# A change to a kernel

A Trainium2 kernel in Tile. Each change is traced through the code before it is run; then its result is given, and at the end why.

## The inputs

From the reference program:

~~~python
D_MODEL = 1024
BATCH = 1
SEQ = 1024
DEPTH = 2
GRID_W = 64
CTX_LEN = 256
HEAD_DIM = 64
NORM_EPS = 1e-6
ATT_HEADS = 4
ATT_KV_HEADS = 2
ATT_GROUP = ATT_HEADS // ATT_KV_HEADS
ATT_WIDTH = ATT_HEADS * HEAD_DIM
WINDOW = 128
ATT_BLOCK = 128
ROPE_BASE = 10000.0
SSD_HEADS = 6
SSD_HEAD_DIM = 64
SSD_GROUPS = 2
SSD_STATE = 128
SSD_CHUNK = 128
SSD_CONV_W = 5
SSD_D_INNER = SSD_HEADS * SSD_HEAD_DIM
SSD_CONV_CH = SSD_D_INNER + 2 * SSD_GROUPS * SSD_STATE
DN_HEADS = 6
DN_HEAD_K = 64
DN_HEAD_V = 64
DN_CHUNK = 64
DN_CONV_W = 5
DN_D_K = DN_HEADS * DN_HEAD_K
DN_D_V = DN_HEADS * DN_HEAD_V
DN_CONV_CH = 2 * DN_D_K + DN_D_V
D_MIX = ATT_WIDTH + SSD_D_INNER + DN_D_V
D_FF = 4 * D_MODEL
IN_SIZES = (ATT_WIDTH, ATT_KV_HEADS * HEAD_DIM, ATT_KV_HEADS * HEAD_DIM,
            SSD_CONV_CH, SSD_D_INNER, 2 * SSD_HEADS,
            DN_CONV_CH, DN_D_V, 2 * DN_HEADS, 2 * DN_HEADS)
D_IN = sum(IN_SIZES)
kernel_name = 'hymba_ssd_swa_gdn_prefix_dit'
~~~

The reference program's inputs, by name, type and shape:

~~~text
x: float32 [1, 1024, 1024]
c: float32 [1, 1024]
ctx: float32 [1, 256, 1024]
c_ctx: float32 [1024]
w_ada: float32 [2, 1024, 6144]
b_ada: float32 [2, 6144]
norm_g: float32 [2, 4, 1024]
w_in: float32 [2, 1024, 3364]
w_out: float32 [2, 1024, 1024]
attn_sink: float32 [2, 4]
ssd_conv_w: float32 [2, 896, 5]
ssd_conv_b: float32 [2, 896]
ssd_A_log: float32 [2, 2, 6]
ssd_dt_bias: float32 [2, 2, 6]
ssd_D: float32 [2, 6]
ssd_norm_g: float32 [2, 384]
dn_conv_w: float32 [2, 1152, 5]
dn_A_log: float32 [2, 2, 6]
dn_dt_bias: float32 [2, 2, 6]
dn_norm_g: float32 [2, 64]
w_mlp1: float32 [2, 1024, 4096]
w_mlp2: float32 [2, 4096, 1024]
~~~

## The kernel

This version passes the check below. Parts that the changes do not touch are left out, as marked.

~~~python
from contextlib import ExitStack
import numpy as np
import concourse.bass as bass
import concourse.tile as tile
from concourse import mybir
from concourse._compat import with_exitstack
F32 = mybir.dt.float32
F32R = mybir.dt.float32r
BF16 = mybir.dt.bfloat16
AF = mybir.ActivationFunctionType
ALU = mybir.AluOpType
AX = mybir.AxisListType
MULT, ADD, SUB, MAX = ALU.mult, ALU.add, ALU.subtract, ALU.max
# ... lines 14 to 16 left out
T = LT + LC
# ... lines 18 to 21 left out
NU = T // 128
# ... lines 23 to 26 left out
CN = ("ident", "ones", "uinc", "linc", "ustr", "lstr", "uinc64", "linc64", "perm", "tri", "ustr64", "lstr64", "pair", "neg", "amp", "amn")
NF = 10
UB = ((0, 1, 2, 9, 3), (8, 4, 7, 5, 6))
UPOS = {u: (b, i) for b, us in enumerate(UB) for i, u in enumerate(us)}
def _consts():
# ... lines 32 to 36 left out
    c["ones"] = (p >= 0) & (f >= 0)
# ... lines 38 to 43 left out
    c["pair"] = same
# ... lines 45 to 66 left out
        ps = row if d < 32 else col
# ... lines 68 to 72 left out
def _fm(w, cols):
    w = w[:, :, cols]
    n = w.shape[2] // 128
    return np.ascontiguousarray(w.reshape(DEPTH, KB, 128, n, 128).transpose(0, 3, 2, 1, 4))
def _rows(v):
    return np.broadcast_to(v.reshape(DEPTH, 1, -1), (DEPTH, 128, int(np.prod(v.shape[1:]))))
def _prep(i):
# ... lines 80 to 107 left out
    o["prm"] = np.concatenate([_rows(f[n]) for n in (
# ... lines 109 to 114 left out
def rfirst(c):
    return 3 - c if c < 4 else 23 - c
@with_exitstack
def kernel_body(ctx: ExitStack, tc: tile.TileContext, a: dict, out: bass.AP, dbg=None):
    nc = tc.nc
    V, S, G, P = nc.vector, nc.scalar, nc.gpsimd, nc.tensor
    PSUM = bass.MemoryType.PSUM
    dram = ctx.enter_context(tc.tile_pool(name="dram", bufs=1, space=bass.MemoryType.DRAM))
    cp = ctx.enter_context(tc.tile_pool(name="cp", bufs=1))
    mp = ctx.enter_context(tc.tile_pool(name="mp", bufs=1))
# ... lines 125 to 127 left out
    C = {n: cst[:, i] for i, n in enumerate(CN[:NF])}
    identb = cp.tile([128, 128], BF16, name="identb")
    V.tensor_copy(out=identb, in_=C["ident"])
    CB, CR = {}, {}
    with tc.tile_pool(name="cs0", bufs=1) as c0:
# ... lines 133 to 138 left out
    pair = CR["pair"].bitcast(F32)
# ... lines 140 to 145 left out
    S.activation(out=sc, in_=sc, func=AF.Silu)
    wp = ctx.enter_context(tc.tile_pool(name="wp", bufs=3))
# ... lines 148 to 152 left out
        S.copy(out=wh, in_=raw)
        eng.tensor_tensor(out=wl, in0=raw, in1=wh.bitcast(F32), op=SUB)
        return [w.rearrange("p (a b) -> p a b", b=128) for w in (wh, wl)]
    def proj(src, pss, xs, eng):
        for g in range(2):
            wh, wl = split_w(src[:, 4 * g:4 * g + 4].rearrange("p a b -> p (a b)"), eng)
            for ci, ps in pss.items():
                n = CHUNKS[ci][1]
                for k in range(4):
                    for j, (w_, x_) in enumerate(((wh, xs[ci][0]), (wh, xs[ci][1]), (wl, xs[ci][0]))):
                        P.matmul(out=ps[:, :n], lhsT=w_[:, k], rhs=x_[:, 4 * g + k, :n],
# ... lines 164 to 171 left out
        V.tensor_scalar(out=ngt, in0=ngt, scalar1=-1.0, scalar2=None, op0=MULT)
        mods[l] = [mod, bt, ngt, {}, {}]
    def ada(l, g, ap_, pp, sbp=None):
        mod, bt, ngt, s1s, ggs = mods[l]
        ps = pp.tile([128, 512], F32, tag="aps", name="aps")
        for r in range(2):
            for k in range(KB):
                w = ap_.tile([128, 4, 256], F32, tag="aw", name="aw")
                nc.sync.dma_start(out=w, in_=a["wada"][l, g, r, k])
                for q in range(4):
                    P.matmul(out=ps[32 * q:32 * q + 32, 256 * r:256 * r + 256], lhsT=sc[:, k], rhs=w[:, q],
                             start=(k == 0), stop=(k == KB - 1), tile_position=(0, 32 * q))
        sb = sbp.tile([128, 512], F32, tag="t2", name="asb", bufs=8) if sbp else ap_.tile([128, 512], F32, tag="asb", name="asb", bufs=1)
        S.copy(out=sb, in_=ps)
        pt = pp.tile([128, 512], F32, tag="aps", name="apt")
        for m in range(4):
            P.transpose(out=pt[:, m * 128:(m + 1) * 128], in_=sb[:, m * 128:(m + 1) * 128], identity=C["ident"])
        for m in range(4):
            V.tensor_tensor(
# ... lines 191 to 193 left out
                op=ADD)
        if g in (0, 2):
            w_ = g // 2
            s1 = mp.tile([128, KB, 2], F32, tag=f"s1{w_}{l}", name=f"s1{w_}{l}")
            sl = (8, 32)[w_]
            V.scalar_tensor_tensor(out=s1, in0=mod[:, sl:sl + 8], scalar=1.0,
                                   in1=ngt[:, 2 * w_].unsqueeze(2).to_broadcast([128, KB, 2]), op0=ADD, op1=MULT)
# ... lines 201 to 208 left out
    def nrsqrt(ps, n, scale, pool, tag, tag2, **kw):
        y = pool.tile([128, 512], F32, tag=tag, name=tag, **kw)
        S.activation(out=y[:, :n], in_=ps[:, :n], func=AF.Abs_reciprocal_sqrt, scale=scale, bias=epst)
        h = pool.tile([128, 512], F32, tag=tag2, name=tag2, **kw)
        S.activation(out=h[:, :n], in_=y[:, :n], func=AF.Square, scale=float(np.sqrt(0.5 * scale)))
        V.scalar_tensor_tensor(out=h[:, :n], in0=ps[:, :n], scalar=EPS / scale, in1=h[:, :n], op0=ADD, op1=MULT)
        V.scalar_tensor_tensor(out=y[:, :n], in0=h[:, :n], scalar=1.5, in1=y[:, :n], op0=SUB, op1=MULT)
        return y
    def rstd_of(src, n, pool, pp):
        accs = []
        for half in range(2):
# ... lines 220 to 222 left out
            for b in range(4 * half + 1, 4 * half + 4):
                sq = pool.tile([128, 512], F32, tag="t2", name="nsq", bufs=8)
                S.activation(out=sq[:, :n], in_=src(b), func=AF.Square)
                eng.tensor_tensor(out=acc[:, :n], in0=acc[:, :n], in1=sq[:, :n], op=ADD)
            accs.append(acc)
        ps = pp.tile([128, 512], F32, tag="nps", name="nps")
        for j, acc in enumerate(accs):
            P.matmul(out=ps[:, :n], lhsT=C["ones"], rhs=acc[:, :n], start=(j == 0), stop=(j == 1))
        return nrsqrt(ps, n, 1.0 / D, pool, "t2", "t2", bufs=8)
    def prenorm(l, w, h, ci, hi, lo, pool, pp):
# ... lines 233 to 235 left out
        r = rstd_of(lambda b: h[:, b, :n], n, pool, pp)
        for b in range(KB):
# ... lines 238 to 240 left out
            V.scalar_tensor_tensor(out=lo[:, b, :n], in0=q[:, :n], scalar=sh[:, b, c:c + 1],
                                   in1=hi[:, b, :n].bitcast(F32), op0=ADD, op1=SUB)
    def postnorm(l, w, y, ci, hsrc, pool, pp):
# ... lines 244 to 246 left out
        r = rstd_of(lambda b: y[:, b, :n], n, pool, pp)
        for b in range(KB):
# ... lines 249 to 252 left out
            G.tensor_tensor(out=y[:, b, :n], in0=q[:, :n], in1=ht[:, :n], op=ADD)
    def mixer_params(l):
        t = mp.tile([128, 58], F32, tag="prm", name="prm")
        nc.sync.dma_start(out=t, in_=a["prm"][l])
# ... lines 257 to 265 left out
        S.activation(out=ae, in_=t[:, 24:48], func=AF.Exp)
        sk8 = mp.tile([128, 4], F32, tag="sk8", name="sk8")
        V.tensor_scalar(out=sk8, in0=t[:, 48:52], scalar1=8.0, scalar2=None, op0=MULT)
        return dict(dtb=t[:, 0:24], ae=ae, sink=t[:, 48:52], sk8=sk8, Dp=t[:, 52:58], cw=cw, cb=cb, sg=sg, dg=dg)
    def gates(l, ap_, pool, prm):
        raw = ap_
        x = pool.tile([128, NU, 24], F32, name="gx")
        V.tensor_tensor(out=x, in0=raw[:, :, 0:24], in1=prm["dtb"].unsqueeze(1).to_broadcast([128, NU, 24]), op=ADD)
        e = pool.tile([128, NU, 24], F32, name="ge")
        S.activation(out=e, in_=x, func=AF.Abs)
        S.activation(out=e, in_=e, func=AF.Exp, scale=-1.0)
        z = pool.tile([128, NU, 24], F32, name="gz")
        V.tensor_scalar(out=z, in0=e, scalar1=2.0, scalar2=None, op0=ADD)
        V.reciprocal(out=z, in_=z)
        V.tensor_tensor(out=z, in0=z, in1=e, op=MULT)
        w = pool.tile([128, NU, 24], F32, name="gw")
        V.tensor_tensor(out=w, in0=z, in1=z, op=MULT)
        V.tensor_scalar(out=e, in0=w, scalar1=2.0 / 17, scalar2=None, op0=MULT)
        for k in (15, 13, 11, 9, 7, 5, 3):
            V.scalar_tensor_tensor(out=e, in0=e, scalar=2.0 / k, in1=w, op0=ADD, op1=MULT)
        V.scalar_tensor_tensor(out=e, in0=e, scalar=2.0, in1=z, op0=ADD, op1=MULT)
        sp = mp.tile([128, NU, 24], F32, tag="sp", name="sp")
        V.scalar_tensor_tensor(out=sp, in0=x, scalar=0.0, in1=e, op0=MAX, op1=ADD)
        ag = mp.tile([128, NU, 24], F32, tag="ag", name="ag")
        V.scalar_tensor_tensor(out=ag, in0=sp, scalar=-1.0, in1=prm["ae"].unsqueeze(1).to_broadcast([128, NU, 24]), op0=MULT, op1=MULT)
        beta = mp.tile([128, NU, 12], F32, tag="beta", name="beta")
        S.activation(out=beta, in_=raw[:, :, 24:36], func=AF.Sigmoid)
        return sp, ag, beta
    def in_proj(l, hl, prm, R, es):
        last = l == DEPTH - 1
        ip = es.enter_context(tc.tile_pool(name=f"ip{l}", bufs=2))
        i1 = es.enter_context(tc.tile_pool(name=f"i1{l}", bufs=1))
        pp = es.enter_context(tc.tile_pool(name=f"ipp{l}", bufs=4, space=PSUM))
# ... lines 299 to 304 left out
        def block(bi, ctxs=True):
            cis = [ci for ci in range(3) if ctxs or ci]
            pss = {ci: pp.tile([128, 512], F32, tag="ps", name="ps") for ci in cis}
            proj(a["winf"][l, bi], pss, hl, G)
            return [CHUNKS[ci] + (pss[ci],) for ci in cis]
        def conv(bi, ctxs=True):
# ... lines 311 to 316 left out
            w = prm["cw"]
            bias = prm["cb"][:, bi - 9:bi - 8] if bi >= 9 else 0.0
            S.activation(out=acc[:, lo:hi], in_=u[:, lo:hi], func=AF.Identity, scale=w[:, bi, 0:1], bias=bias)
            for k in range(1, 5):
                V.scalar_tensor_tensor(out=acc[:, lo:hi], in0=u[:, lo + k:hi + k], scalar=w[:, bi, k:k + 1], in1=acc[:, lo:hi], op0=MULT, op1=ADD)
# ... lines 322 to 326 left out
        def to_tm(s, dst):
            for u0 in (0, 4, 8):
                n = min(4, NU - u0)
                ps = Q["p"].tile([128, 4, 128], F32, tag="pq", name="pq")
                for j in range(n):
                    P.transpose(out=ps[:, j], in_=s[:, (u0 + j) * 128:(u0 + j + 1) * 128], identity=C["ident"])
                st = ip.tile([128, 4, 128], F32, tag="st", name="st", bufs=1)
                S.copy(out=st[:, :n], in_=ps[:, :n])
                nc.sync.dma_start(out=dst(u0, n), in_=st[:, :n])
        def l2n(s, scale, tp):
            for t0, n in CHUNKS:
# ... lines 338 to 340 left out
                P.matmul(out=ps[:, :n], lhsT=pair, rhs=sq[:, :n], start=True, stop=True)
                r = nrsqrt(ps, n, 1.0, tp, "lsq", "lsq", bufs=4)
                V.scalar_tensor_tensor(out=s[:, t0:t0 + n], in0=s[:, t0:t0 + n], scalar=-scale, in1=r[:, :n], op0=MULT, op1=MULT)
        gr = R["gdn"]
# ... lines 345 to 350 left out
        def tok_major(gi, units, evac, tp):
# ... lines 352 to 358 left out
            for u in units:
                ci = 0 if u < 2 else (1 if u < 6 else 2)
                o = u * 128 - CHUNKS[ci][0]
                ps = pp.tile([128, 512], F32, tag="ps", name="pst")
                n = 0
                for k in range(KB):
                    for x_, w_ in ((0, wh), (1, wh), (0, wl)):
                        P.matmul(out=ps[:, :274], lhsT=hl[ci][x_][:, k, o:o + 128], rhs=w_[:, k],
# ... lines 367 to 369 left out
        def put_z(u, ps, c0, c1, o, tp):
            z = tp.tile([128, 274], F32, tag="zt", name="zt", bufs=2)
            S.activation(out=z[:, :c1 - c0], in_=ps[:, c0:c1], func=AF.Silu)
            nc.sync.dma_start(out=R["ssd"][u, :, 1152 + o:1152 + o + c1 - c0], in_=z[:, :c1 - c0])
        def first(extra):
            with ExitStack() as e1:
                tp = e1.enter_context(tc.tile_pool(name=f"tm{l}", bufs=1))
                Q["p"] = e1.enter_context(tc.tile_pool(name=f"ipa{l}", bufs=3, space=PSUM))
# ... lines 378 to 386 left out
                nc.sync.dma_start(out=R["attv"], in_=vst)
                sp, ag, beta = gates(l, raw, tp, prm)
# ... lines 389 to 405 left out
            return sp, ag, beta
        def open_rest(es2):
            Q["p"] = es2.enter_context(tc.tile_pool(name=f"ipb{l}", bufs=1, space=PSUM))
        def rest():
            sr = R["ssd"]
            for j in range(3):
                s = conv(9 + j)
                to_tm(s, lambda u0, n, j=j: sr[u0:u0 + n, :, 128 * j:128 * j + 128].rearrange("u p f -> p u f"))
            for j in range(2):
                s = conv(12 + j)
                to_tm(s, lambda u0, n, j=j: sr[u0:u0 + n, :, 384 + 128 * j:512 + 128 * j].rearrange("u p f -> p u f"))
                nc.sync.dma_start(out=sr[:, :, 640 + 128 * j:768 + 128 * j].rearrange("u p f -> p u f"),
                                  in_=s.rearrange("p (u f) -> p u f", f=128))
            for j in range(2):
                s = conv(14 + j, ctxs=not last)
                u0 = 2 if last else 0
                nc.sync.dma_start(out=sr[u0:, :, 896 + 128 * j:1024 + 128 * j].rearrange("u p f -> p u f"),
                                  in_=s.rearrange("p (u f) -> p u f", f=128)[:, u0:])
            for j in range(3):
                ctxs = j == 2 or not last
                dst = ip.tile([128, T], F32, tag="sil", name="atq")
                for t0, n, ps in block(16 + j, ctxs=ctxs):
                    if t0 < LC:
                        S.copy(out=dst[:, t0:t0 + n], in_=ps[:, :n])
                        continue
                    rope = ip.tile([128, 2, 512], F32, tag="acc", name="rope", bufs=1)
                    nc.sync.dma_start(out=rope, in_=a["rope"][:, :, t0 - LC:t0 - LC + n])
                    x = ip.tile([128, 512], F32, tag="rx", name="rx", bufs=1)
                    S.copy(out=x, in_=ps)
                    rt = Q["p"].tile([128, 512], F32, tag="pq", name="rt")
                    P.matmul(out=rt, lhsT=C["perm"], rhs=x, start=True, stop=True)
                    y = ip.tile([128, 512], F32, tag="ry", name="ry", bufs=1)
                    V.tensor_tensor(out=y, in0=rt, in1=rope[:, 1], op=MULT)
                    G.tensor_tensor(out=x, in0=x, in1=rope[:, 0], op=MULT)
                    G.tensor_tensor(out=dst[:, t0:t0 + n], in0=x, in1=y, op=ADD)
                if j < 2:
                    u0 = 2 if last else 0
                    nc.sync.dma_start(out=R["attq"][u0:, :, j].rearrange("u p f -> p u f"),
# ... lines 444 to 461 stand in the diff
        V.tensor_copy(out=gh, in_=g)
        gl = gp1.tile([128, NU, 2, 6], F32, name="gl")
        V.tensor_tensor(out=gl, in0=g, in1=gh.bitcast(F32), op=SUB)
        def seg(mask, d):
            ps = pp.tile([128, 512], F32, tag="pp", name="seg")
            lt = C[mask] if mask in C else CR[mask].bitcast(F32)
            P.matmul(out=ps[:, :60], lhsT=lt, rhs=g[:, :, d], start=True, stop=True)
            return ps[:, :60].rearrange("p (u h) -> p u h", h=6)
        beg = gp1.tile([128, 2, NU, 6], F32, name="beg")
        edec = gp1.tile([128, 2, NU, 6], F32, name="edec")
        nbeta = gp1.tile([128, 2, 2, 32], F32, name="nbeta")
        egl = mp.tile([128, 2 * NU, 6], F32, tag="egl", name="egl")
        V.memset(nbeta, 0.0)
        for d in range(2):
            t = seg(("uinc64", "linc64")[d], d)
            S.activation(out=beg[:, d], in_=t, func=AF.Exp)
# ... lines 478 to 493 stand in the diff
        bc = lambda x: x.unsqueeze(2).to_broadcast([128, 6, 64])
        tri = C["tri"].rearrange("p (d i) -> p d i", d=2)
        neg = CB["neg"].rearrange("p (d i) -> p d i", d=2)
        def put(d, u, o, t):
# ... lines 498 to 505 stand in the diff
            kq = gp2.tile([128, 6, 2, 64], F32, tag="kq", name="kq")
            nc.sync.dma_start(out=kq, in_=R["gdn"][u][:, 0:768].rearrange("p (h k t) -> p h k t", h=6, k=2))
            kks = []
            for hh in range(2):
                ps = pp.tile([128, 512], F32, tag="pp", name="kk")
                kk = ps[:, :384].rearrange("p (h x) -> p h x", h=3)
                for h3 in range(3):
                    for c in range(2):
                        cs = slice(64 * c, 64 * c + 64)
                        P.matmul(out=kk[cs, h3], lhsT=kq[cs, 3 * hh + h3, 0], rhs=kq[cs, 3 * hh + h3].rearrange("p k t -> p (k t)"),
                                 start=True, stop=True)
                kks.append(kk)
            for d in range(2):
                am = []
                for x in (gh.bitcast(F32), gl):
                    t = gp2.tile([128, 6, 64], F32R, tag="am", name="am", bufs=2)
                    G.tensor_tensor(out=t, in0=bc(x[:, u, d]), in1=tri[:, d].unsqueeze(1).to_broadcast([128, 6, 64]), op=MULT)
                    am.append(t)
                ps = pp.tile([128, 512], F32, tag="pp", name="gD")
                Dm = ps[:, :384].rearrange("p (h i) -> p h i", h=6)
                P.matmul(out=Dm, lhsT=identb, rhs=neg[:, d].unsqueeze(1).to_broadcast([128, 6, 64]), start=True, stop=False)
                for j in range(2):
                    P.matmul(out=Dm, lhsT=CR[("lstr64", "ustr64")[d]], rhs=am[j], start=False, stop=(j == 1))
                E = gp2.tile([128, 6, 64], F32, tag="E", name="E")
                S.activation(out=E, in_=Dm, func=AF.Exp)
                L = Ls[d]
                st = None
                if not skip:
                    st = gp2.tile([128, 3, 6, 64], F32, tag="st3", name="st2")
                for hh in range(2):
# ... lines 536 to 538 left out
                if not skip:
                    ps = pp.tile([128, 512], F32, tag="pp", name="eg")
                    eg_ = ps[:, :384].rearrange("p (h i) -> p h i", h=6)
                    for j in range(2):
                        P.matmul(out=eg_, lhsT=CR["pair"], rhs=am[j], start=(j == 0), stop=(j == 1))
                    eg = gp2.tile([128, 6, 64], F32, tag="E", name="eg")
                    S.activation(out=eg, in_=eg_, func=AF.Exp)
                    V.tensor_tensor(out=st[:, 1], in0=kq[:, :, 1], in1=eg, op=MULT)
                    put(d, u, 1152, st[:, 0:2].rearrange("p a h i -> p (a h i)"))
        def invert(d, b, L):
            A = gp2.tile([128, 32, 32], F32, tag="Ai", name="Ai", bufs=1)
            X = gp2.tile([128, 32, 32], F32, tag="Xi", name="Xi", bufs=1)
            B = gp2.tile([128, 32], F32, tag="Bi", name="Bi")
            tmp = gp2.tile([128, 256], F32, tag="ti", name="ti", bufs=1)
            qa, qb = (0, 1) if d == 0 else (1, 0)
            ca, cb = slice(32 * qa, 32 * qa + 32), slice(32 * qb, 32 * qb + 32)
            sas = [slice(64 * c + 32 * qa, 64 * c + 32 * qa + 32) for c in range(2)]
            sbs = [slice(64 * c + 32 * qb, 64 * c + 32 * qb + 32) for c in range(2)]
# ... lines 557 to 563 left out
            for k in (range(1, 31) if d == 0 else range(30, 0, -1)):
                rows = slice(k + 1, 32) if d == 0 else slice(0, k)
                cols = slice(0, k) if d == 0 else slice(k + 1, 32)
# ... lines 567 to 570 left out
                V.tensor_tensor(out=X[:, rows, cols], in0=X[:, rows, cols], in1=tt, op=ADD)
# ... lines 572 to 575 left out
            Xr = gp2.tile([128, 32, 32], F32, tag="Ai", name="Xr", bufs=1)
            V.transpose(out=Xr.rearrange("p n j -> p j n"), in_=X.rearrange("p i j -> p j i"))
            Q = gp2.tile([128, 32, 32], F32, tag="Xi", name="Q", bufs=1)
            for n0 in (0, 15):
                ps = pp.tile([128, 512], F32, tag="pp", name="gQ")
                q_ = ps[:, :480].rearrange("p (n j) -> p n j", j=32)
                for n in range(15):
                    for c in range(2):
                        P.matmul(out=q_[sbs[c], n], lhsT=L[sas[c], n0 + n, cb], rhs=Xr[sas[c], n0 + n], start=True, stop=True,
                                 tile_position=(sas[c].start, sbs[c].start))
# ... lines 586 to 588 left out
            for n0 in (0, 15):
                ps = pp.tile([128, 512], F32, tag="pp", name="gT")
                q_ = ps[:, :480].rearrange("p (n j) -> p n j", j=32)
                for n in range(15):
                    for c in range(2):
                        P.matmul(out=q_[sas[c], n], lhsT=Q[sbs[c], n0 + n], rhs=L[sbs[c], n0 + n, cb], start=True, stop=True,
                                 tile_position=(sbs[c].start, sas[c].start))
# ... lines 596 to 598 left out
        def finish(u, Ts):
            r = gp2.tile([128, 768], F32, tag="kq", name="grec")
            nc.sync.dma_start(out=r, in_=R["gdn"][u][:, 768:1536])
# ... lines 602 to 604 left out
            for d in range(2):
                T_ = Ts[d]
                bek = gp2.tile([128, 6, 64], F32, tag="be", name="bek")
                G.tensor_tensor(out=bek, in0=ktm, in1=bc(beg[:, d, u]), op=MULT)
                bv = gp2.tile([128, 6, 64], F32, tag="be", name="bv")
                G.tensor_tensor(out=bv, in0=vtm, in1=bc(bt[:, u, d]), op=MULT)
                st = gp2.tile([128, 3, 6, 64], F32, tag="st3", name="st3")
                G.tensor_tensor(out=st[:, 2], in0=ktm, in1=bc(edec[:, d, u]), op=MULT)
                ps = pp.tile([128, 512], F32, tag="pp", name="wT")
                w = ps[:, :384].rearrange("p (h i) -> p h i", h=6)
                for h in range(6):
                    for c in range(2):
                        cs = slice(64 * c, 64 * c + 64)
                        P.matmul(out=w[cs, h], lhsT=bek[cs, h], rhs=T_[cs, n0 + h], start=True, stop=True)
                S.mul(out=st[:, 1], in_=w, mul=-1.0)
                ps = pp.tile([128, 512], F32, tag="pp", name="gu")
                w = ps[:, :384].rearrange("p (h i) -> p h i", h=6)
                for h in range(6):
                    for c in range(2):
                        cs = slice(64 * c, 64 * c + 64)
                        P.matmul(out=w[cs, h], lhsT=T_[cs, n0 + h], rhs=bv[cs, h], start=True, stop=True)
                S.copy(out=st[:, 0], in_=w)
                put(d, u, 0, st.rearrange("p a h i -> p (a h i)"))
        Ls = {}
        def prep_all(b):
            for d in range(2):
                t = gp2.tile([128, 32, 64], F32, tag="Lb", name="Lb", bufs=4)
                G.memset(t[:, 30:32], 0.0)
                Ls[d, b] = t
            for u in UB[b]:
                prep(u, (Ls[0, b], Ls[1, b]))
        prep_all(0)
        invert(0, 0, Ls[0, 0])
        prep_all(1)
        invert(1, 0, Ls[1, 0])
        for u in UB[0]:
            finish(u, (Ls[0, 0], Ls[1, 0]))
        for d in range(2):
            invert(d, 1, Ls[d, 1])
        for u in UB[1]:
            finish(u, (Ls[0, 1], Ls[1, 1]))
# ... lines 646 to 654 stand in the diff
            S.activation(out=sq, in_=oacc[:, u], func=AF.Square)
            ss = gp2.tile([128, 6], F32, tag="oss", name="oss")
            V.tensor_reduce(out=ss, in_=sq, axis=AX.X, op=ADD)
            G.tensor_scalar(out=ss, in0=ss, scalar1=1.0 / 64, scalar2=EPS, op0=MULT, op1=ADD)
            G.tensor_tensor(out=ss, in0=ss, in1=mhalf, op=ALU.pow)
            V.tensor_tensor(out=sq, in0=oacc[:, u], in1=ss.unsqueeze(2).to_broadcast([128, 6, 64]), op=MULT)
            z = gp2.tile([128, 3, 128], F32, tag="oz", name="oz")
            nc.sync.dma_start(out=z, in_=R["zg"][:, :, u * 128:u * 128 + 128].rearrange("j p t -> p j t"))
            ps = gpc.tile([128, 512], F32, tag="ops", name="on")
            for j in range(3):
# ... lines 665 to 670 stand in the diff
            cs_ = (s, rfirst(s))
            skip = last and s < 4
# ... lines 673 to 679 stand in the diff
                for cs in halves:
                    P.matmul(out=vp[cs, h], lhsT=r[cs, 1, h], rhs=St[cs, h], start=True, stop=True)
            vn = gp2.tile([128, 6, 64], F32, tag="vn", name="vn")
            V.tensor_tensor(out=vn, in0=vp, in1=r[:, 0], op=ADD)
            nS = None
# ... lines 685 to 700 stand in the diff
                for h in range(6):
                    for cs in halves:
                        P.matmul(out=op_[cs, h], lhsT=r[cs, 4, h], rhs=St[cs, h], start=True, stop=False)
# ... lines 704 to 714 stand in the diff
                    finish(u)
    def ssd(l, sp, ag, R, prm, es):
# ... lines 717 to 723 stand in the diff
        def seg(mask, d):
            ps = pp.tile([128, 512], F32, tag="pp", name="sseg")
            P.matmul(out=ps[:, :60], lhsT=C[mask], rhs=a4[:, :, d], start=True, stop=True)
            return ps[:, :60].rearrange("p (u h) -> p u h", h=6)
        ea = s1.tile([128, 2, NU, 6], F32, name="ea")
        wst = s1.tile([128, 2, NU, 6], F32, name="wst")
        dec = s1.tile([128, 2, NU, 6], F32, name="dec")
        for d in range(2):
            S.activation(out=ea[:, d], in_=seg(("uinc", "linc")[d], d), func=AF.Exp)
            S.activation(out=wst[:, d], in_=seg(("lstr", "ustr")[d], d), func=AF.Exp)
            V.tensor_tensor(out=wst[:, d], in0=wst[:, d], in1=dt[:, :, d], op=MULT)
            S.activation(out=dec[:, d], in_=seg("ones", d), func=AF.Exp)
        bc = lambda x: x.unsqueeze(2).to_broadcast([128, 6, 64])
        Hr = s1.tile([128, NU, 6, 64], F32, name="Hr")
        V.memset(Hr[:, 1], 0.0)
        def state(d, u, xt, btm):
            xw = s2.tile([128, 6, 64], F32, tag="xw", name="xw")
            G.tensor_tensor(out=xw, in0=xt, in1=bc(wst[:, d, u]), op=MULT)
            ps = pp.tile([128, 512], F32, tag="pp", name="sst")
            for g_ in range(2):
                P.matmul(out=ps[:, g_ * 192:g_ * 192 + 192], lhsT=btm[:, g_], rhs=xw[:, 3 * g_:3 * g_ + 3], start=True, stop=True)
            return ps[:, :384].rearrange("p (h v) -> p h v", h=6)
        for o, u in enumerate(REV[:-1]):
            nu = REV[o + 1]
            r = s2.tile([128, 640], F32, tag="sr", name="sr1")
            nc.sync.dma_start(out=r, in_=R["ssd"][u][:, 0:640])
            st = state(1, u, r[:, 0:384].rearrange("p (h v) -> p h v", h=6), r[:, 384:640].rearrange("p (g n) -> p g n", g=2))
            t = s2.tile([128, 6, 64], F32, tag="std", name="std")
            G.tensor_tensor(out=t, in0=Hr[:, u], in1=bc(dec[:, 1, u]), op=MULT)
            V.tensor_tensor(out=Hr[:, nu], in0=st, in1=t, op=ADD)
# ... lines 754 to 756 left out
        for u in range(NU):
# ... lines 758 to 760 left out
            nc.sync.dma_start(out=r[:, :nrec], in_=R["ssd"][u][:, 0:nrec])
            xt = r[:, 0:384].rearrange("p (h v) -> p h v", h=6)
            btm = r[:, 384:640].rearrange("p (g n) -> p g n", g=2)
            if not skip:
                bfm = r[:, 640:896].rearrange("p (g n) -> p g n", g=2)
                cfm = r[:, 896:1152].rearrange("p (g n) -> p g n", g=2)
                ps = pp.tile([128, 512], F32, tag="pp", name="sG")
                for g_ in range(2):
                    P.matmul(out=ps[:, g_ * 128:g_ * 128 + 128], lhsT=bfm[:, g_], rhs=cfm[:, g_], start=True, stop=True)
                Gm = []
                for mk in ("uinc", "linc"):
                    gm = s2.tile([128, 2, 128], F32, tag="gm" + mk, name="gm" + mk)
                    V.tensor_tensor(out=gm, in0=ps[:, :256].rearrange("p (g i) -> p g i", g=2),
                                    in1=C[mk].unsqueeze(1).to_broadcast([128, 2, 128]), op=MULT)
                    Gm.append(gm)
                ams = []
                for d, mk in ((0, "uinc"), (1, "linc")):
                    am = s2.tile([128, 6, 128], F32, tag="sam", name="sam")
                    G.tensor_tensor(out=am, in0=a4[:, u, d].unsqueeze(2).to_broadcast([128, 6, 128]),
                                    in1=C[mk].unsqueeze(1).to_broadcast([128, 6, 128]), op=MULT)
                    ams.append(am)
                E = s2.tile([128, 6, 128], F32, tag="sE", name="sE", bufs=1)
                for hh in range(2):
                    ps = pp.tile([128, 512], F32, tag="pp", name="sD")
                    P.matmul(out=ps[:, :384], lhsT=C["lstr"], rhs=ams[0][:, 3 * hh:3 * hh + 3], start=True, stop=False)
                    P.matmul(out=ps[:, :384], lhsT=C["ustr"], rhs=ams[1][:, 3 * hh:3 * hh + 3], start=False, stop=True)
                    S.activation(out=E[:, 3 * hh:3 * hh + 3], in_=ps[:, :384].rearrange("p (h i) -> p h i", h=3), func=AF.Exp)
                yps = pp.tile([128, 512], F32, tag="pp", name="sy")
# ... lines 789 to 797 left out
                for h in range(6):
                    for d in range(2):
                        P.matmul(out=yps[:, h * 64:h * 64 + 64], lhsT=M[d][:, h // 3, h % 3], rhs=xd[d][:, h], start=(d == 0), stop=(d == 1))
                y = s2.tile([128, 6, 64], F32, tag="sy", name="sy")
                G.tensor_tensor(out=y, in0=xt, in1=bc(prm["Dp"]), op=MULT)
                V.tensor_tensor(out=y, in0=y, in1=yps[:, :384].rearrange("p (h v) -> p h v", h=6), op=ADD)
                for d, H in ((0, Hf), (1, Hr[:, u])):
                    ps = pp.tile([128, 512], F32, tag="pp", name="sof")
                    for g_ in range(2):
                        P.matmul(out=ps[:, g_ * 192:g_ * 192 + 192], lhsT=cfm[:, g_], rhs=H[:, 3 * g_:3 * g_ + 3], start=True, stop=True)
                    yo = s2.tile([128, 6, 64], F32, tag="syo", name="syo")
                    V.tensor_tensor(out=yo, in0=ps[:, :384].rearrange("p (h v) -> p h v", h=6), in1=bc(ea[:, d, u]), op=MULT)
                    G.tensor_tensor(out=y, in0=y, in1=yo, op=ADD)
# ... lines 811 to 815 left out
                G.tensor_scalar(out=ssq[:, u], in0=ssq[:, u], scalar1=1.0 / 192, scalar2=EPS, op0=MULT, op1=ADD)
# ... lines 817 to 819 left out
                ps = pp.tile([128, 512], F32, tag="pp", name="syT")
                for j in range(3):
                    P.transpose(out=ps[:, j * 128:j * 128 + 128], in_=gy.rearrange("p g x -> p (g x)")[:, j * 128:j * 128 + 128], identity=C["ident"])
                m = s2.tile([128, 3, 128], F32, tag="smx", name="smx")
                V.tensor_tensor(out=m, in0=ps[:, :384].rearrange("p (j t) -> p j t", j=3), in1=prm["sg"].unsqueeze(2).to_broadcast([128, 3, 128]), op=MULT)
                nc.sync.dma_start(out=R["mix"][2:5, :, u * 128:u * 128 + 128].rearrange("j p t -> p j t"), in_=m)
            if u < NU - 1:
# ... lines 827 to 830 left out
                V.tensor_tensor(out=nH, in0=st, in1=t, op=ADD)
                Hf = nH
    def att(l, R, prm, es):
        last = l == DEPTH - 1
        a2 = es.enter_context(tc.tile_pool(name=f"at2{l}", bufs=2))
        pp = es.enter_context(tc.tile_pool(name=f"atp{l}", bufs=3, space=PSUM))
        a1 = es.enter_context(tc.tile_pool(name=f"at1{l}", bufs=1))
        kf = a1.tile([128, T], F32, name="attk")
        nc.sync.dma_start(out=kf, in_=R["attk"])
        vt = a1.tile([128, NU, 128], F32, name="attv")
        nc.sync.dma_start(out=vt, in_=R["attv"])
        for u in range(2 if last else 0, NU):
            q = a2.tile([128, 2, 128], F32, tag="aq", name="aq")
            nc.sync.dma_start(out=q, in_=R["attq"][u])
# ... lines 845 to 877 left out
            for h in range(4):
                gq, ga = h // 2, h % 2
                hs = slice(64 * gq, 64 * gq + 64)
                pss = []
                for b in range(nb):
                    ps = pp.tile([128, 512], F32, tag="pp", name="asc")
# ... lines 884 to 886 left out
                    for x in todo:
                        if x[0] == "s":
                            _, _, c0, s0, n = x
                            P.matmul(out=ps[:, c0:c0 + n], lhsT=q[hs, ga], rhs=kf[hs, s0:s0 + n], start=(c0 == 0),
                                     stop=not any(y[0] == "m" for y in todo), skip_group_check=True)
                        else:
                            _, _, c0, nm, o0, n = x
                            P.matmul(out=ps[:, c0:c0 + n], lhsT=identb, rhs=CB[nm][:, o0:o0 + n], start=False, stop=True, skip_group_check=True)
# ... lines 895 to 897 left out
                V.tensor_scalar(out=nm4[:, h:h + 1], in0=mx[:, h, 0:1], scalar1=prm["sk8"][:, h:h + 1], scalar2=-0.125, op0=MAX, op1=MULT)
                for b in range(nb):
                    S.activation(out=Pm[:, h, b * cb:(b + 1) * cb], in_=pss[b][:, :cb], func=AF.Exp, scale=0.125, bias=nm4[:, h:h + 1],
                                 accum_out=sm[:, h, b:b + 1])
            V.tensor_tensor(out=es4, in0=prm["sink"], in1=nm4, op=ADD)
            S.activation(out=es4, in_=es4, func=AF.Exp)
            for b in range(nb):
                V.tensor_tensor(out=es4, in0=es4, in1=sm[:, :, b], op=ADD)
            V.reciprocal(out=es4, in_=es4)
            ops = pp.tile([128, 512], F32, tag="pp", name="aop")
            nkb = nk // 128
            for h in range(4):
                PT = a2.tile([128, 5, 128], F32, tag="aPT", name="aPT", bufs=1)
                for s0 in range(0, nkb, 4):
                    n = min(4, nkb - s0)
                    ps = pp.tile([128, 512], F32, tag="pp", name="apT")
                    for j in range(n):
                        P.transpose(out=ps[:, j * 128:j * 128 + 128], in_=Pm[:, h, (s0 + j) * 128:(s0 + j) * 128 + 128], identity=C["ident"])
                    S.copy(out=PT[:, s0:s0 + n], in_=ps[:, :n * 128].rearrange("p (s q) -> p s q", q=128))
                for j in range(nkb):
                    P.matmul(out=ops[:, h * 64:h * 64 + 64], lhsT=PT[:, j], rhs=vt[:, vts[j], 64 * (h // 2):64 * (h // 2) + 64],
# ... lines 919 to 921 left out
            ps = pp.tile([128, 512], F32, tag="pp", name="aoT")
            for j in range(2):
                P.transpose(out=ps[:, j * 128:j * 128 + 128], in_=o.rearrange("p h d -> p (h d)")[:, j * 128:j * 128 + 128], identity=C["ident"])
            m = a2.tile([128, 2, 128], F32, tag="amix", name="amix")
            S.copy(out=m, in_=ps[:, :256].rearrange("p (j t) -> p j t", j=2))
            nc.sync.dma_start(out=R["mix"][0:2, :, u * 128:u * 128 + 128].rearrange("j p t -> p j t"), in_=m)
# ... lines 928 to 932 left out
    R = []
    for l in range(DEPTH):
        R.append(dict(
            gdn=dram.tile([NU, 128, 1536], F32, name=f"rg{l}"),
            step=dram.tile([2 * NU, 128, 1920], F32, name=f"rt{l}"),
            ssd=dram.tile([NU, 128, 1536], F32, name=f"rs{l}"),
            attq=dram.tile([NU, 128, 2, 128], F32, name=f"rq{l}"),
            attk=dram.tile([128, T], F32, name=f"rk{l}"),
            attv=dram.tile([128, NU, 128], F32, name=f"rv{l}"),
            zg=dram.tile([3, 128, T], F32, name=f"rz{l}"),
            mix=dram.tile([KB, 128, T], F32, name=f"rm{l}")))
    HL = {}
    def hilo(ci):
        n = CHUNKS[ci][1]
        return [HL["p"].tile([128, KB, n], F32R, tag=f"t{n}", name=f"t{x}{n}", bufs=4 if n == 512 else 2) for x in "hl"]
    hls = ExitStack()
    HL["p"] = hls.enter_context(tc.tile_pool(name="hl0", bufs=1))
    for l in range(DEPTH):
        ada_init(l)
    ahl = {}
    with tc.tile_pool(name="n0", bufs=2) as npool, tc.tile_pool(name="n0p", bufs=2, space=PSUM) as npp, \
            tc.tile_pool(name="adaw", bufs=5) as ap_, tc.tile_pool(name="adap", bufs=2, space=PSUM) as app:
        hs = {}
        for ci, (t0, n) in enumerate(CHUNKS):
            if ci == 2:
                ada(0, 0, ap_, app)
            h = npool.tile([128, KB, n], F32, tag=f"h{n}", name="h0", bufs=n // 256)
            nc.sync.dma_start(out=h, in_=a["hT"][:, :, t0:t0 + n].rearrange("k p t -> p k t"))
            hs[ci] = h
        for ci in range(3):
            ahl[ci] = hilo(ci)
            prenorm(0, 0, hs[ci], ci, ahl[ci][0], ahl[ci][1], npool, npp)
    for l in range(DEPTH):
# ... lines 966 to 986 stand in the diff
                    nc.sync.dma_start(out=dbg[f"{k}{l}"][:, :, 256 * l:], in_=r[k][:, :, 256 * l:])
        hls = ExitStack()
        HL["p"] = hls.enter_context(tc.tile_pool(name=f"hl{l + 1}", bufs=1))
        mhl = {}
        passes = [[1], [2]] if last else [[0, 1], [2]]
        with ExitStack() as es:
            hp = es.enter_context(tc.tile_pool(name=f"mh{l}", bufs=5))
            rp = es.enter_context(tc.tile_pool(name=f"mr{l}", bufs=2))
            yp = es.enter_context(tc.tile_pool(name=f"my{l}", bufs=1))
            pp = es.enter_context(tc.tile_pool(name=f"mpx{l}", bufs=3, space=PSUM))
            py = es.enter_context(tc.tile_pool(name=f"mpy{l}", bufs=3, space=PSUM))
            npp = es.enter_context(tc.tile_pool(name=f"mnp{l}", bufs=1, space=PSUM))
            def new_y(ci):
                n = CHUNKS[ci][1]
                return yp.tile([128, KB, n], F32, tag=f"y{n}", name="y", bufs=n // 256)
            def load_mix(ci):
                t0, n = CHUNKS[ci]
                mh = hilo(ci)
                for k in (2, 3, 4, 5, 6, 7, 0, 1):
                    t = rp.tile([128, 512], F32, tag="t2", name="mxr", bufs=8)
                    nc.sync.dma_start(out=t[:, :n], in_=r["mix"][k, :, t0:t0 + n])
                    S.copy(out=mh[0][:, k], in_=t[:, :n])
                    V.tensor_tensor(out=mh[1][:, k], in0=t[:, :n], in1=mh[0][:, k].bitcast(F32), op=SUB)
                return mh
            mx = {ci: load_mix(ci) for ci in passes[0]}
            for pi, ps_ in enumerate(passes):
                ys = {ci: new_y(ci) for ci in ps_}
                for m in range(KB):
                    pss = {ci: pp.tile([128, 512], F32, tag="pu", name="po") for ci in ps_}
                    proj(a["wout"][l, m], pss, mx, V)
                    for ci in ps_:
# ... lines 1018 to 1027 left out
            if not last:
                ap_ = es.enter_context(tc.tile_pool(name=f"adawm{l}", bufs=2))
                app = es.enter_context(tc.tile_pool(name=f"adapm{l}", bufs=1, space=PSUM))
            for pi, ps_ in enumerate(passes):
                ys = {ci: new_y(ci) for ci in ps_}
                hid = {}
                def up(blk):
                    pss = {ci: pp.tile([128, 512], F32, tag="pu", name="pu") for ci in ps_}
# ... lines 1036 to 1047 left out
                def down(g):
                    for m in range(KB):
                        wh, wl = split_w(a["w2"][l, g, m].rearrange("p k f -> p (k f)"), V)
                        for ci in ps_:
# ... lines 1052 to 1054 left out
                            for k in range(4):
                                hh, hl = hid[4 * g + k, ci]
                                for w_, x_ in ((wh, hh), (wh, hl), (wl, hh)):
                                    P.matmul(out=ps[:, :n], lhsT=w_[:, k], rhs=x_, start=(i == 0), stop=(i == 11))
# ... lines 1059 to 1061 left out
                            else:
                                V.tensor_tensor(out=ys[ci][:, m], in0=ps[:, :n], in1=ys[ci][:, m], op=ADD)
# ... lines 1064 to 1073 left out
                for ci in ps_:
# ... lines 1075 to 1078 left out
                    else:
                        nc.sync.dma_start(out=hd[l + 1][:, :, t0:t0 + n].rearrange("k p t -> p k t"), in_=ys[ci])
                        ahl[ci] = hilo(ci)
                        prenorm(l + 1, 0, ys[ci], ci, ahl[ci][0], ahl[ci][1], rp, npp)
    hls.close()
# ... lines 1084 to 1086 left out
def kernel(**inputs):
# ... lines 1088 to 1091 left out
    for name, v in _prep(inputs).items():
        arrays[f"in_{name}_dram"] = v
        aps[name] = nc.dram_tensor(f"in_{name}_dram", v.shape, mybir.dt.from_np(v.dtype), kind="ExternalInput").ap()
# ... lines 1095 to 1099 left out
~~~

## The check

Each version is built for the chip and then run in the instruction-level simulator with its race detector on. The run must end, and the outputs must be finite and agree with the reference within bounds. A version can fail by a data race, a semaphore race, a deadlock, NaN or inf, wrong values, a read of memory that it has not written, or a refusal by the build. The simulator fills memory that was never written with NaN and refuses most reads of bytes that still belong to an earlier tile. Tile gives a tile its slot at its first write; tiles of one tag take their slots in the order in which the code first writes them, while other ready work may be reordered; a deadlock over slots is found when the kernel is built.

## Change 1, to the kernel above

~~~diff
--- before.py
+++ after.py
@@ -444,18 +444,19 @@
                                       in_=dst.rearrange("p (u f) -> p u f", f=128)[:, u0:])
                 else:
                     nc.sync.dma_start(out=R["attk"], in_=dst)
+        def gate_z():
             for j in range(3):
                 s = ip.tile([128, T], F32, tag="sil", name="zg")
                 for t0, n, ps in block(19 + j, ctxs=not last):
                     S.activation(out=s[:, t0:t0 + n], in_=ps[:, :n], func=AF.Silu)
                 t0 = LC if last else 0
                 nc.sync.dma_start(out=R["zg"][j, :, t0:], in_=s[:, t0:])
-        return first, open_rest, rest
+        return first, open_rest, rest, gate_z
     def gdn_local(l, ag, beta, R, es):
         last = l == DEPTH - 1
-        gp1 = es.enter_context(tc.tile_pool(name=f"gp1{l}", bufs=1))
-        gp2 = es.enter_context(tc.tile_pool(name=f"gp2{l}", bufs=2))
-        pp = es.enter_context(tc.tile_pool(name=f"gpp{l}", bufs=3, space=PSUM))
+        gp1 = es.enter_context(tc.tile_pool(name=f"gp1{l}", bufs=1, side="right"))
+        gp2 = es.enter_context(tc.tile_pool(name=f"gp2{l}", bufs=2, side="right"))
+        pp = es.enter_context(tc.tile_pool(name=f"gpp{l}", bufs=3, space=PSUM, side="right"))
         g = ag.rearrange("p u (w d h) -> p u w d h", w=2, d=2)[:, :, 1]
         bt = beta.rearrange("p u (d h) -> p u d h", d=2)
         gh = gp1.tile([128, NU, 2, 6], F32R, name="gh")
@@ -478,16 +479,18 @@
             V.tensor_tensor(out=beg[:, d], in0=beg[:, d], in1=bt[:, :, d], op=MULT)
             t = seg(("lstr64", "ustr64")[d], d)
             S.activation(out=edec[:, d], in_=t, func=AF.Exp)
-            t = seg("pair", d)
-            et = gp1.tile([128, NU, 6], F32, tag="et", name="et")
-            S.activation(out=et, in_=t, func=AF.Exp)
+            hs = slice(64 * d, 64 * d + 64)
             for hf in range(2):
-                sl = slice(64 * hf, 64 * hf + 64)
+                ps = pp.tile([128, 512], F32, tag="pp", name="seg")
+                P.matmul(out=ps[:, :60], lhsT=C["ones"][64 * hf:64 * hf + 64], rhs=g[64 * hf:64 * hf + 64, :, d], start=True, stop=True)
+                t = ps[hs, :60].rearrange("p (u h) -> p u h", h=6)
                 if d == 0:
-                    V.tensor_copy(out=egl[sl, hf:2 * NU:2], in_=et[sl])
+                    S.activation(out=egl[hs, hf:2 * NU:2], in_=t, func=AF.Exp)
                 else:
+                    et = gp1.tile([128, NU, 6], F32, tag="et", name="et")
+                    S.activation(out=et[hs], in_=t, func=AF.Exp)
                     for u in range(NU):
-                        V.tensor_copy(out=egl[sl, rfirst(2 * u + hf)], in_=et[sl, u])
+                        V.tensor_copy(out=egl[hs, rfirst(2 * u + hf)], in_=et[hs, u])
             for u in range(NU):
                 b, i = UPOS[u]
                 V.tensor_scalar(out=nbeta[:, d, b, i * 6:i * 6 + 6], in0=bt[:, u, d], scalar1=-1.0, scalar2=None, op0=MULT)
@@ -498,8 +501,7 @@
             for c in range(2):
                 ch = 2 * u + c
                 s_ = ch if d == 0 else rfirst(ch)
-                cs = slice(64 * c, 64 * c + 64)
-                nc.sync.dma_start(out=R["step"][s_, cs, o:o + t.shape[1]], in_=t[cs])
+                nc.sync.dma_start(out=R["step"][s_, 64 * d:64 * d + 64, o:o + t.shape[1]], in_=t[64 * c:64 * c + 64])
         def prep(u, Ls):
             skip = last and u < 2
             i = UPOS[u][1]
@@ -646,9 +648,9 @@
         return egl
     def gdn_scan(l, egl, R, prm, es):
         last = l == DEPTH - 1
-        gp1 = es.enter_context(tc.tile_pool(name=f"gc1{l}", bufs=1))
-        gp2 = es.enter_context(tc.tile_pool(name=f"gc2{l}", bufs=2))
-        gpc = es.enter_context(tc.tile_pool(name=f"gpc{l}", bufs=1, space=PSUM))
+        gp1 = es.enter_context(tc.tile_pool(name=f"gc1{l}", bufs=1, side="right"))
+        gp2 = es.enter_context(tc.tile_pool(name=f"gc2{l}", bufs=2, side="right"))
+        gpc = es.enter_context(tc.tile_pool(name=f"gpc{l}", bufs=1, space=PSUM, side="right"))
         oacc = gp1.tile([128, NU, 6, 64], F32, name="oacc")
         def finish(u):
             sq = gp2.tile([128, 6, 64], F32, tag="osq", name="osq")
@@ -665,6 +667,7 @@
                 P.transpose(out=ps[:, j * 128:j * 128 + 128], in_=sq.rearrange("p h v -> p (h v)")[:, j * 128:j * 128 + 128], identity=C["ident"])
             V.scalar_tensor_tensor(out=z, in0=ps[:, :384].rearrange("p (j t) -> p j t", j=3), scalar=prm["dg"][:, 0:1], in1=z, op0=MULT, op1=MULT)
             nc.sync.dma_start(out=R["mix"][5:8, :, u * 128:u * 128 + 128].rearrange("j p t -> p j t"), in_=z)
+        halves = (slice(0, 64), slice(64, 128))
         St = gp2.tile([128, 6, 64], F32, tag="St", name="St", bufs=3)
         V.memset(St, 0.0)
         for s in range(2 * NU):
@@ -673,7 +676,6 @@
             nr = 3 if skip else 5
             r = gp2.tile([128, 5, 6, 64], F32, tag="stp", name="stp", bufs=3)
             nc.sync.dma_start(out=r[:, :nr], in_=R["step"][s][:, :nr * 384].rearrange("p (a h i) -> p a h i", a=nr, h=6))
-            halves = [slice(64 * (ch % 2), 64 * (ch % 2) + 64) for ch in cs_]
             vps = gpc.tile([128, 512], F32, tag="vps", name="vps")
             vp = vps[:, :384].rearrange("p (h v) -> p h v", h=6)
             for h in range(6):
@@ -685,16 +687,13 @@
             if s < 2 * NU - 1:
                 sd = gp2.tile([128, 6, 64], F32, tag="sd", name="sd")
                 G.tensor_tensor(out=sd, in0=St, in1=egl[:, s].unsqueeze(2).to_broadcast([128, 6, 64]), op=MULT)
-                sps = gpc.tile([128, 512], F32, tag="sps", name="sps")
+                sps = gpc.tile([128, 512], F32, tag="vps", name="sps")
                 sp_ = sps[:, :384].rearrange("p (h v) -> p h v", h=6)
                 for h in range(6):
                     for cs in halves:
-                        P.matmul(out=sp_[64 - cs.start:128 - cs.start, h], lhsT=r[cs, 2, h], rhs=vn[cs, h], start=True, stop=True,
-                                 tile_position=(cs.start, 64 - cs.start))
+                        P.matmul(out=sp_[cs, h], lhsT=r[cs, 2, h], rhs=vn[cs, h], start=True, stop=True)
                 nS = gp2.tile([128, 6, 64], F32, tag="St", name="St", bufs=3)
-                for cs in halves:
-                    ns = slice(64 - cs.start, 128 - cs.start)
-                    V.tensor_tensor(out=nS[ns], in0=sp_[ns], in1=sd[cs], op=ADD)
+                V.tensor_tensor(out=nS, in0=sp_, in1=sd, op=ADD)
             if not skip:
                 ops = gpc.tile([128, 512], F32, tag="ops", name="ops")
                 op_ = ops[:, :384].rearrange("p (h v) -> p h v", h=6)
@@ -704,11 +703,12 @@
                     for cs in halves:
                         P.matmul(out=op_[cs, h], lhsT=r[cs, 3, h], rhs=vn[cs, h], start=False, stop=True)
                 for d, (ch, cs) in enumerate(zip(cs_, halves)):
-                    dst = oacc[cs, ch // 2]
+                    q = 64 * (ch % 2)
+                    dst = oacc[q:q + 64, ch // 2]
                     if (ch < rfirst(ch)) == (d == 0):
                         S.copy(out=dst, in_=op_[cs])
                     else:
-                        V.tensor_tensor(out=dst, in0=dst, in1=op_[cs], op=ADD)
+                        V.tensor_tensor(out=dst, in0=op_[cs], in1=dst, op=ADD)
             St = nS
             for u in range(2 if last else 0, NU):
                 if max(2 * u + 1, rfirst(2 * u), rfirst(2 * u + 1)) == s:
@@ -717,7 +717,7 @@
         last = l == DEPTH - 1
         s1 = es.enter_context(tc.tile_pool(name=f"sd1{l}", bufs=1))
         s2 = es.enter_context(tc.tile_pool(name=f"sd2{l}", bufs=2))
-        pp = es.enter_context(tc.tile_pool(name=f"spp{l}", bufs=2, space=PSUM))
+        pp = es.enter_context(tc.tile_pool(name=f"spp{l}", bufs=3, space=PSUM))
         aw = ag[:, :, 0:12]
         dt = sp[:, :, 0:12].rearrange("p u (d h) -> p u d h", d=2)
         a4 = aw.rearrange("p u (d h) -> p u d h", d=2)
@@ -966,21 +966,30 @@
         last = l == DEPTH - 1
         r = R[l]
         prm = mixer_params(l)
+        es_scan = ExitStack()
         with ExitStack() as e2:
-            first, open_rest, rest = in_proj(l, ahl, prm, r, e2)
+            first, open_rest, rest, gate_z = in_proj(l, ahl, prm, r, e2)
             def extra(es_):
                 ap_ = es_.enter_context(tc.tile_pool(name=f"adaw{l}", bufs=3))
                 app = es_.enter_context(tc.tile_pool(name=f"adap{l}", bufs=1, space=PSUM))
                 return lambda g_: ada(l, g_, ap_, app)
             sp, ag, beta = first(extra)
             open_rest(e2)
-            egl = gdn_local(l, ag, beta, r, e2)
-            rest()
+            with ExitStack() as e3:
+                egl = gdn_local(l, ag, beta, r, e3)
+                rest()
+            p0 = tc.cur_priority
+            tc.cur_priority = p0 + 3000
+            gate_z()
+            p1 = tc.cur_priority
+            tc.cur_priority = p0
+            gdn_scan(l, egl, r, prm, es_scan)
+            tc.cur_priority = p1
         hls.close()
         with ExitStack() as e2:
-            gdn_scan(l, egl, r, prm, e2)
             ssd(l, sp, ag, r, prm, e2)
             att(l, r, prm, e2)
+        es_scan.close()
         if dbg is not None:
             for k in ("mix",):
                 if f"{k}{l}" in dbg:
~~~

### Trace

1. The hunks in order.
 - `in_proj`: the loop that writes `R["zg"]` becomes `gate_z()`; tags `sil`, `ps` and the `wp` weights.
 - `gdn_local`: pools `gp1`, `gp2`, `gpp` get `side="right"`.
 - `egl`: the `pair` sums become two K=64 matmuls with `C["ones"]`; partitions are now chosen by direction `d`; `et` is made per half.
 - `put`: the DRAM half of `R["step"]` is `64*d` instead of `64*c`.
 - `gdn_scan`: its pools go to the right; `halves` is constant; `sps` takes tag `vps`; the cross-half matmul and the split add disappear; `oacc` writes shift partitions.
 - `ssd`: `spp` goes from 2 to 3 banks.
 - Driver: `e3` holds the local pools, `es_scan` the scan pools; `cur_priority` is raised by 3000 for `gate_z`, and the scan is emitted before `hls.close()`.

2. Order of zg. The reader is `finish`: `nc.sync.dma_start(out=z, in_=R["zg"][:, :, u * 128:...])`. The writer is `nc.sync.dma_start(out=R["zg"][j, :, t0:], in_=s[:, t0:])` in `gate_z()`. `gate_z()` stands before `gdn_scan(...)` in the code, so the read is recorded after its writer and carries a dependency, whatever the priorities. In the last layer zg is written from token `LC`=256, and `finish` runs for u from 2, token 256. No unwritten bytes are read.

3. Does the lowered priority close a slot cycle? The scan comes first by priority. `finish(u)` takes the one `ops` slot for `on`, and releases it after `V.scalar_tensor_tensor(out=z, ...)`, which waits for zg. The next step's `ops` then waits for `gate_z`. `gate_z` needs `sil` (earlier users are in `first`, `rest` or `gate_z`), `ps` in `ipp`, and `wp` weights. None of these is held by a scan tile. The scan pools reuse right-hand bytes of `gp1`/`gp2`, whose users are all in `gdn_local`, which does not wait for `gate_z`. `ssd` is traced from `p1`, later than both. The graph is one-way: `gate_z` to scan. Closed.

4. PSUM banks. Local phase: `ipp` 4, `ipb` 1, `gpp` 3, making 8. `gate_z` and scan: 4 + 1 and `gpc` with tags `vps`, `ops`, making 7. Mixer phase: `gpc` 2 + `spp` 3 + `atp` 3 = 8. Before the change it was 3 + 2 + 3 = 8. Every phase fits.

5. Pool nesting. Left: `hl`, then the `e2` pools, closed in that order reversed, with `hls.close()` after `e2`. Right: the `e3` pools open and close before the `es_scan` pools open. `e2` closes while `es_scan` is open, which is sound only if the sides are separate stacks; the argument `side="right"` says as much, and no printed line contradicts it. `es_scan.close()` comes before the next `hls` pool opens.

6. SBUF. The new coexistence is the `in_proj` pools, `hl` and the scan pools. Scan: `oacc` 15 KiB, `stp` 3 × 7.5 = 22.5, `St` 4.5, and two each of `osq`, `oz`, `vn`, `sd` at 1.5, making 12. The sum is near 54 KiB. The local pools that sat beside the same `in_proj` pools need `Lb` 4 × 8 = 32, `st3` 9, `kq` 6, `Ai` and `Xi` 8, and `am`, `E`, `be` 3 each, plus `ti` 1: already 65 KiB. The new phase is smaller than the one it follows. The mixer phase holds the same SBUF pools as before.

7. Step records. `rfirst` maps 0..3 to 3..0 and 4..19 to 19..4, so it is its own inverse. d=0, ch=0 writes record 0, partitions 0:64. d=1, ch=3 writes record 0, partitions 64:128. Record 10: d=0 ch=10, d=1 ch=13. Record 19: ch=19 and ch=4. Each record receives both halves exactly once. Fields: `finish` puts columns 0:1152 and `prep` puts 1152:1920. In the last layer u<2 omits the second, and steps s<4 read `nr`=3 fields, exactly chunks 0..3. The source `t[64 * c:64 * c + 64]` moves to another partition half through dim 0 of a DMA, which is legal.

8. egl. For hf=0, `lhsT=C["ones"][0:64]` (K=64, M=128) and `rhs=g[0:64, :, d]` (60 columns) give the sum over chunk 2u on all 128 partitions; hf=1 uses rows 64:128. For d=0, `egl[0:64, hf:20:2]` is [64,10,6] and `t` is [64,10,6]. For d=1, `et[64:128]` is written and `et[hs, u]` is read, the same partitions; the destination is `egl[64:128, rfirst(2u+hf)]`, twenty distinct slots. All of `egl` is written. `ones` is within the first ten names, so it is in `C`, fp32 like `g`.
 Can the two row tiles collide in a bank? The Trainium skill's PSUM page says TensorE writes from different row tiles of one tiling mode into one bank and quadrant at the same time raise an error. Each hf takes a fresh `pp` tile, and live tiles never share a bank; reuse waits for the activation that reads the tile. Closed. `et` with one buffer is rewritten only after its ten copies, with no later reader.

9. Scan state. At s=0, `St` is zeroed on all partitions. Half 0:64 now stays direction 0 and half 64:128 direction 1. Every matmul has lhsT, rhs and output on the same `cs`: tiles (0,0) and (64,64), disjoint quadrants. `sd` multiplies `St` by `egl[:, s]`, whose halves are directions at step s. The decay, key and state halves agree at s=0, s=10 (chunks 10, 13) and s=18. `V.tensor_tensor(out=nS, in0=sp_, in1=sd)` has one PSUM input. The old code moved state between halves because the parity flips each step; with directions fixed, that crossing is not needed, including at 3 to 4, where d=1 goes from chunk 0 to 19.

10. Tag `vps` with one slot: vps(s), sps(s), vps(s+1). `vps` is released when `vn` is computed; `sps` matmuls need `vn` anyway. vps(s+1) needs `nS`, which is the read that releases `sps`. At s=19 there is no `sps`. No cycle.

11. Accumulation in `op_`. Per h, both halves start, then both add with `start=False`. The PSUM page says the clear covers the bank × quadrants written; the halves own different quadrants and head h is complete before h+1 starts. The order is safe.

12. `oacc`. At s=0, d=0: ch 0, q=0, source 0:64. d=1: ch 3, q=64, source 64:128. At s=1, d=0: ch 1, source 0:64, q=64: a shift through `S.copy`. Is this legal? Each operand carries its own start address, and both starts are quadrant boundaries with 64 partitions. For the add, `in0=op_[cs]` is PSUM and `in1=dst` is SBUF. The skill's VectorE page restricts two SBUF inputs in different quadrants; here only one is in SBUF. First writer: ch 10 is copied at s=10 by d=0 (10<13), and added at s=13 by d=1 (10<13 with d=1 is false). ch 13 is copied by d=1 at s=10 and added at s=13. No read precedes the copy. `finish(u)` still waits for the maximum of the relevant steps, and includes both chunks.

13. Names: `rest` and `gate_z` close over `ip`, `block`, `last`; the unpacking has four names. Parts of lines 557 to 604 are left out, but the diff does not alter them.

14. Weighing. No fault follows from the printed lines. The riskiest new access is the shifted PSUM read in `V.tensor_tensor(out=dst, in0=op_[cs], in1=dst, op=ADD)`, closed by its single SBUF input; next is the priority change, closed by `gate_z()` being traced before `gdn_scan`. What remains open is builder handling of `side` and `cur_priority`. The forecast is a pass.

Verdict before the run: it passes the check (chance of passing: 86 in 100).

### Result

The version passed the check.

## Why change 1 passed

A near version produced NaN or inf:

~~~text
NonfiniteError: rz0_104 has 49152 nan elements, 100%
~~~

From that version to this one:

~~~diff
--- before.py
+++ after.py
@@ -979,6 +979,11 @@
                 egl = gdn_local(l, ag, beta, r, e3)
                 rest()
+            p0 = tc.cur_priority
+            tc.cur_priority = p0 + 3000
+            gate_z()
+            p1 = tc.cur_priority
+            tc.cur_priority = p0
             gdn_scan(l, egl, r, prm, es_scan)
-            gate_z()
+            tc.cur_priority = p1
         hls.close()
         with ExitStack() as e2:
~~~

The version holds because `gate_z()` is traced before `gdn_scan(l, egl, r, prm, es_scan)`. `finish` in the scan loads `z` from `R["zg"]`, which only `gate_z` writes, through `nc.sync.dma_start(out=R["zg"][j, :, t0:], in_=s[:, t0:])`. Tile records a read-after-write dependency from accesses already traced. Lowering the urgency with `tc.cur_priority = p0 + 3000` and restoring `p0` for the scan changes what is preferred among ready work, but leaves that dependency.

The near version called `gdn_scan` first and `gate_z()` after it. The reads of `R["zg"]` then had no earlier writer to wait for. Its message, `rz0_104 has 49152 nan elements, 100%`, names the layer 0 `rz0` buffer. The count equals one load in `finish`: 3 x 128 x 128 = 49152, all still the NaN fill of never-written memory. That this is the load into `z` is likely, by name and count. The rule is the read-after-write tracking in program order, seen in the code order and confirmed by the message.

On a chip. No chip run of this version is shown, and a pass in the simulator leaves that open.

The trace in hindsight. The forecast was right. Step 2 decided it: the writer "stands before `gdn_scan(...)` in the code", so the read depends on it whatever the priorities. The near version's NaN confirms that this order matters. Step 3's one-way argument is borne out, since the build found no slot cycle. Recounted: 54 KiB for the scan and 65 KiB for the listed local tiles, 8, 7 and 8 banks, and records 0, 10 and 19. Step 5 rested on a guess about `side="right"` as a separate stack, and step 14 left `side` and `cur_priority` open; the pass shows that the builder accepts both here. Step 14 ranked the shifted PSUM read above the zg order, though the near run shows the zg order to be the easier break.

To carry over. When a producer is split into its own function and given a later priority, check that its call still stands in the code before the call that reads its DRAM buffer; priority may delay the producer, but Tile's read-after-write tracking gives the read something to wait for only if the writer is traced earlier.
